# A change to a kernel

A Trainium2 kernel in Tile for eight cores. Each change is traced through the code before it is run; then its result is given, and at the end why.

## The inputs

From the reference program:

~~~python
D_MODEL = 1024
BATCH = 1
SEQ = 256
DEPTH = 2
N_EVEN = (DEPTH + 1) // 2
N_ODD = DEPTH // 2
D_FF = 2816
N_MOD = 9
EPS = 1e-6
ATT_HEADS = 4
ATT_QK_DIM = 64
ATT_V_DIM = 2 * ATT_QK_DIM
QK_COLS = ATT_HEADS * 2 * ATT_QK_DIM
ATT_WIDTH = ATT_HEADS * ATT_V_DIM
Q_BLOCK = 128
POOL_WINDOWS = (2, 4, 8, 16)
POOL_GROUPS = len(POOL_WINDOWS)
POOL_WIDTH = D_MODEL // 2
POOL_GROUP_DIM = POOL_WIDTH // POOL_GROUPS
AB_IN_WIDTH = 2 * QK_COLS + ATT_WIDTH + POOL_WIDTH
MIX_WIDTH = ATT_WIDTH + POOL_WIDTH
CONV_WIDTH = D_MODEL
CONV_K = 3
kernel_name = "hybrid_diffattn_pool_shortconv_macaron_adaln"
_drawn_inputs = setup_float32
def setup_float32(seed: int = 0) -> dict:
    key = jax.random.key(0)
    ks = jax.random.split(key, 24)
    f32 = jnp.float32
    def nrm(k, shape, scale):
        return jax.random.normal(k, shape, f32) * scale
    D = D_MODEL
    return {
        "x": nrm(ks[0], (BATCH, SEQ, D), 1.0),
        "c": nrm(ks[1], (BATCH, D), 1.0),
        "norm_g": 1.0 + nrm(ks[2], (DEPTH, 3, D), 0.05),
        "w_ada": nrm(ks[3], (DEPTH, D, N_MOD * D), D ** -0.5),
        "b_ada": nrm(ks[4], (DEPTH, N_MOD * D), 0.02),
        "ffn_wg": nrm(ks[5], (DEPTH, 2, D, D_FF), D ** -0.5),
        "ffn_wu": nrm(ks[6], (DEPTH, 2, D, D_FF), D ** -0.5),
        "ffn_wd": nrm(ks[7], (DEPTH, 2, D_FF, D), D_FF ** -0.5),
        "w_in_ab": nrm(ks[8], (N_EVEN, D, AB_IN_WIDTH), D ** -0.5),
        "qk_norm_g": 1.0 + nrm(ks[9], (N_EVEN, 2, ATT_QK_DIM), 0.05),
        "lambda_q1": nrm(ks[10], (N_EVEN, ATT_QK_DIM), 0.1),
        "lambda_k1": nrm(ks[11], (N_EVEN, ATT_QK_DIM), 0.1),
        "lambda_q2": nrm(ks[12], (N_EVEN, ATT_QK_DIM), 0.1),
        "lambda_k2": nrm(ks[13], (N_EVEN, ATT_QK_DIM), 0.1),
        "subln_g": 1.0 + nrm(ks[14], (N_EVEN, ATT_V_DIM), 0.05),
        "pool_w": nrm(ks[15], (N_EVEN, POOL_GROUPS, POOL_GROUP_DIM, POOL_GROUP_DIM), POOL_GROUP_DIM ** -0.5),
        "pool_scale": 1.0 + nrm(ks[16], (N_EVEN, POOL_WIDTH), 0.1),
        "w_out_ab": nrm(ks[17], (N_EVEN, MIX_WIDTH, D), MIX_WIDTH ** -0.5),
        "w_in_c": nrm(ks[18], (N_ODD, D, 3 * CONV_WIDTH), D ** -0.5),
        "conv_w": nrm(ks[19], (N_ODD, CONV_K, CONV_WIDTH), CONV_K ** -0.5),
        "w_out_c": nrm(ks[20], (N_ODD, CONV_WIDTH, D), CONV_WIDTH ** -0.5),
    }
def setup_float32(seed=0):
    import zlib
    import numpy as np
    out = dict(_drawn_inputs(seed))
    spreads = {}
    factors = {'qk_norm_g': 4.14, 'lambda_q1': 8.0, 'lambda_q2': 3.016, 'subln_g': 2.844}
    for name, (base, spread) in spreads.items():
        noise = np.random.default_rng([zlib.crc32(name.encode()), seed]).standard_normal(out[name].shape)
        drawn = base * np.exp(spread * noise) if base else spread * noise
        out[name] = __import__('jax').numpy.asarray(drawn.astype(out[name].dtype))
    for name, factor in factors.items():
        out[name] = (out[name] * factor).astype(out[name].dtype)
    return out
def setup_inputs():
    return {k: jnp.asarray(v).astype(jnp.bfloat16) for k, v in setup_float32(0).items()}
~~~

## The kernel

This version passes the check below. Parts that the changes do not touch are left out, as marked.

~~~python
import math
import numpy as np
import ml_dtypes
import concourse.bass as bass
from concourse import mybir
BF = mybir.dt.bfloat16
F32 = mybir.dt.float32
ALU = mybir.AluOpType
AF = mybir.ActivationFunctionType
AX = mybir.AxisListType
GROUPS = [list(range(8))]
ALL = ("core_a", "core_b", "hbm")
EPS = 1e-6
LAM_INIT = 0.8 - 0.6 * math.exp(-0.3 * 0)
NEG = -1e30
ENG = mybir.EngineType
C_MASK, C_MSA, C_MSB, C_MPB, C_BLK, C_STK, C_END = 0, 256, 320, 384, 448, 576, 640
def _const_tables():
    tab = np.zeros((8, 128, C_END), np.float32)
    p = np.arange(128)[:, None]
    for pid in range(8):
        h, j = pid // 2, pid % 2
# ... lines 23 to 48 left out
def kernel(tc, ins, outs):
# ... lines 50 to 54 left out
    with tc.sbuf_pool(name="wt", bufs=1) as W, tc.sbuf_pool(name="sb", bufs=2) as S, \
# ... lines 56 to 58 left out
        V, A, T, G = nc.vector, nc.scalar, nc.tensor, nc.gpsimd
# ... lines 60 to 62 left out
        bada = W.tile([18, 1024], BF, name="bada")
        pr1 = W.tile([32, 128], BF, name="pr1")
# ... lines 65 to 70 left out
        wa = [W.tile([128, 9216], BF, name=f"wa{l}") for l in range(2)]
        wg = {(l, f): W.tile([128, 8, 352], BF, name=f"wg{l}{f}") for l in range(2) for f in range(2)}
        wu = {(l, f): W.tile([128, 8, 352], BF, name=f"wu{l}{f}") for l in range(2) for f in range(2)}
        wd = {(l, f): W.tile([128, 3, 1024], BF, name=f"wd{l}{f}") for l in range(2) for f in range(2)}
        wqk = W.tile([128, 8, 2, 128], BF, name="wqk")
        wvu = W.tile([128, 8, 2, 128], BF, name="wvu")
        wpool = W.tile([128, 128], BF, name="wpool")
        woab = W.tile([128, 8, 128], BF, name="woab")
        wc = W.tile([128, 8, 3, 128], BF, name="wc")
        woc = W.tile([128, 8, 128], BF, name="woc")
        pieces = []
        def piece(us, out, in_, i=0):
            pieces.append((us, out, in_, i))
        def p_up(key, w, src):
            for q in range(4):
                piece(0.54, w[key][:, 2 * q:2 * q + 2, :],
                      ins[src][key[0], key[1], q * 256:q * 256 + 256].rearrange("(t p) n -> p t n", p=128))
        def p_dn(l, f):
            for k in range(3):
                rows = 128 if k < 2 else 96
                piece(0.78, wd[l, f][0:rows, k, :], ins["ffn_wd"][l, f, k * 128:k * 128 + rows])
        def p_ada(l, i0, i1):
            for i in range(i0, i1):
                piece(0.78, wa[l][:, i * 1024:i * 1024 + 1024],
                      ins["w_ada"][l, bass.ds(pid * 128, 128), i * 1024:i * 1024 + 1024], i)
# ... lines 96 to 100 left out
        def p_sq(dst, src):
            for q in range(2):
                piece(0.73, dst[:, 4 * q:4 * q + 4], src[:, 4 * q:4 * q + 4])
# ... lines 104 to 123 left out
        def feed(us, ev=None):
            bank[0] += us
            last[0] = ev
            while pieces and bank[0] > 0.3:
                t, out, in_, _ = pieces.pop(0)
                d = ld(out=out, in_=in_)
                if ev is not None:
                    tc.add_manual_dep(d.ins, ev.ins.name, sync_dep, reason="load pacing")
                bank[0] -= t
        def need(*tiles):
            def waiting():
                return any(p_[1].tensor is t_[:].tensor or p_[1].tensor.name == t_[:].tensor.name
                           for p_ in pieces for t_ in tiles)
            while waiting():
                feed(max(0.0, 0.31 - bank[0]), last[0])
        ad = A.dma_start
        c8 = W.tile([128, 8], BF, name="c8")
        ad(out=c8[:], in_=ins["c"].rearrange("o (p t) -> p (o t)", t=8))
        xr = W.tile([128, 2, 128], BF, name="xr")
        ad(out=xr[:], in_=ins["x"][0].rearrange("(b p) f -> p b f", p=128))
        idt = W.tile([128, 128], BF, name="idt")
        ad(out=idt[:], in_=id_d[:])
        pr2 = W.tile([32, 128], BF, name="pr2")
        V.memset(pr2[:], 0.0)
        w0c = W.tile([128, 8, 2, 128], BF, name="w0c")
# ... lines 149 to 154 left out
        ccol = W.tile([128, 1], BF, name="ccol")
        tab = W.tile([128, C_END], BF, name="tab")
# ... lines 157 to 159 left out
        def start_chain(n, ev=None):
            while len(chain) < n:
                t, out, in_, _ = pieces.pop(0)
                d = ld(out=out, in_=in_)
                if len(chain) >= 5:
                    tc.add_manual_dep(d.ins, chain[-4].ins.name, sync_dep, reason="load pacing")
                elif ev is not None:
                    tc.add_manual_dep(d.ins, ev.ins.name, sync_dep, reason="load pacing")
                chain.append(d)
        start_chain(2)
        def load_pr2():
            gd(out=pr2[0:3, :], in_=ins["conv_w"][0])
            gd(out=pr2[3:4, :], in_=ins["pool_scale"][:, :])
            gd(out=pr2[4:5, :], in_=ins["subln_g"][:, :])
            for s in range(2):
                gd(out=pr2[5:7, s * 64:s * 64 + 64], in_=ins["qk_norm_g"][0])
            for i, n in enumerate(("lambda_q1", "lambda_k1", "lambda_q2", "lambda_k2")):
                gd(out=pr2[7 + i:8 + i, 0:64], in_=ins[n][:, :])
        ident = idt[:]
        blk = tab[:, C_BLK:C_BLK + 128]
        wide = W.tile([128, 512], BF, name="wide")
        V.memset(wide[:], 1.0)
        ones = wide[:, 0:128]
        def warm(dst, n):
            d = dst.rearrange("p a b -> p (a b)") if len(dst.shape) == 3 else dst
            for _ in range(n):
                mm(d, ones, wide[:, 0:d.shape[1]], start=True, stop=True)
        negh = W.tile([128, 1], F32, name="negh")
        V.memset(negh[:], -0.5)
        epst = W.tile([128, 1], F32, name="epst")
        V.memset(epst[:], EPS)
        early = W.tile([128, 64], BF, name="early")
# ... lines 192 to 194 left out
        vbuf = W.tile([128, 258], BF, name="vbuf")
        V.memset(vbuf[:, 0:2], 0.0)
        coef = W.tile([128, 1], F32, name="coef")
        V.memset(coef[:], 1.0)
        class Exchange:
            def __init__(self, stream, dsts):
                self.cm = tc.collective(replica_groups=GROUPS, shared_outs=dsts, sems=len(dsts), stream=stream)
                self.cc, self.i = self.cm.__enter__(), 0
            def send(self, dst, src, kind, pattern):
                r = self.cc.sems[self.i]
                self.i += 1
                inc = self.cc.remote_dma_broadcast_einops(dst, src, remote_sem=r, **{kind: pattern})
                self.cc.wait_inc(r, inc, acquire=[dst])
                if self.i == len(self.cc.sems):
                    self.cm.__exit__(None, None, None)
        ex = [None]
        def allgather(dst, src):
            ex[0].send(dst, src, "repeat", "R p f -> S p R f")
        def alltoall(dst, src):
            ex[0].send(dst, src, "rearrange", "R p S f -> S p R f")
        def split(dst_hl, src):
            V.tensor_copy(dst_hl[0], src)
            V.tensor_tensor(dst_hl[1], src, dst_hl[0], ALU.subtract)
        spin = PU.tile([128, 512], F32, tag="u", name="spin")
        warm(spin[:], 6)
        cf = W.tile([128, 9], F32, name="cf")
        A.activation(cf[:, 0:8], c8[:], AF.Silu)
        chl = W.tile([128, 9, 2], BF, name="chl")
        split((chl[:, 0:8, 0], chl[:, 0:8, 1]), cf[:, 0:8])
        par = W.tile([128, 64], F32, name="par")
        identf = W.tile([128, 128], F32, name="identf")
        pt_ps = PM.tile([128, 32], BF, tag="m")
        x32 = W.tile([128, 2, 128], F32, name="x32")
        xps = [PM.tile([128, 128], BF, tag="m", name="xp") for hb in range(2)]
        for hb in range(2):
# ... lines 230 to 232 left out
        modv = [W.tile([128, 9], F32, name=f"modv{l}") for l in range(2)]
        avec, gvec, shv = {}, {}, {}
        def derive(l, i0, i1, tmp):
            def v0():
                V.tensor_tensor(modv[l][:, i0:i1], tmp, par[:, l * 9 + i0:l * 9 + i1], ALU.add)
            def v1():
                for s in range(3):
                    if i0 <= 3 * s + 2 < i1:
                        g = gvec[l, s] = W.tile([128, 1], F32, name=f"g{l}{s}")
                        V.tensor_scalar(g[:], modv[l][:, 3 * s + 2:3 * s + 3], 1.0 if s == 1 else 0.5, None, ALU.mult)
            def v15():
                for s in range(3):
                    if i0 <= 3 * s < i1:
                        v = shv[l, s] = W.tile([128, 2], BF, name=f"sh{l}{s}")
                        V.tensor_copy(v[:, 0:1], modv[l][:, 3 * s:3 * s + 1])
                for s in range(3):
                    if i0 <= 3 * s + 1 < i1:
                        a = avec[l, s] = W.tile([128, 1], F32, name=f"a{l}{s}")
                        V.scalar_tensor_tensor(a[:], modv[l][:, 3 * s + 1:3 * s + 2], 1.0,
                                               par[:, 18 + l * 3 + s:19 + l * 3 + s], ALU.add, ALU.mult)
                v2()
            def v2():
                for s in range(3):
                    if i0 <= 3 * s < i1:
                        v = shv[l, s]
                        V.tensor_tensor(v[:, 1:2], modv[l][:, 3 * s:3 * s + 1], v[:, 0:1], ALU.subtract)
            return [v0, v1, v15]
        def mods_mm(l, i0, i1):
            n = i1 - i0
            while any(p_[1].tensor.name == wa[l][:].tensor.name and p_[3] < i1 for p_ in pieces):
                feed(max(0.0, 0.31 - bank[0]), last[0])
            ps = PM.tile([128, 8, n, 2], F32, tag="m", name="mods")
            for i in range(n):
                for m in range(8):
                    col = (i0 + i) * 1024 + m * 128
                    mm(ps[:, m, i, :], wa[l][:, col:col + 128], chl[:, 8, :], start=True, stop=True)
            return ps
        def mods_pack(ps, dst, n):
            f = S.tile([128, 8, n], F32, tag=f"msum{n}", bufs=1, name="msum")
            V.tensor_reduce(f[:], ps[:], AX.X, ALU.add)
            V.tensor_copy(dst[:, :, 0:n], f[:])
            V.tensor_tensor(dst[:, :, n:2 * n], f[:], dst[:, :, 0:n], ALU.subtract)
        def mods_get(l, i0, i1, src):
            n = i1 - i0
            tmp = S.tile([128, n], F32, tag=f"mtmp{l}{i0}", bufs=1, name="mtmp")
            def v():
                V.tensor_reduce(tmp[:], src().rearrange("p s (z i) -> p i s z", z=2), AX.XY, ALU.add)
            return [v] + derive(l, i0, i1, tmp[:])
        ST = ("A", "B")
        class Half:
            pass
        nop = lambda: None
        hv = [Half(), Half()]
        for h_ in hv:
            h_.msg, h_.rn, h_.yq = None, [], []
        def open_ex(stream, what):
            dsts = []
            for w in what.split():
                if w[0] == "m":
                    dsts.append(mrcv[:])
                    continue
                h = hv["AB".index(w[1])]
                n = w[1]
                if w[0] == "r":
                    h.rn.append((S.tile([128, 8, 136], BF, tag="rcv" + n, name="rcv" + n), 128 + int(w[2:] or 0)))
                    dsts.append(h.rn[-1][0][:, :, 0:h.rn[-1][1]])
                elif w[0] == "y":
                    h.yq.append(S.tile([128, 8, 131], BF, tag="y" + n, name="y" + n))
                    dsts.append(h.yq[-1][:])
                else:
                    h.fin = S.tile([128, 8, 128], BF, tag="y" + n, name="fin" + n)
                    dsts.append(h.fin[:])
            ex[0] = Exchange(stream, dsts)
        def y_sq(hb):
            h = hv[hb]
            h.sq = S.tile([128, 128], BF, tag="sq", name="sq")
            A.activation(h.sq[:], x32[:, hb, :], AF.Square)
        def y_msg(hb, l, s, eng):
            h = hv[hb]
            if h.msg is None:
                h.msg = S.tile([128, 131], BF, tag=f"ymsg{hb}", name="ymsg")
            eng.tensor_copy(h.msg[:, 128:130], shv[l, s][:])
            return eng.tensor_scalar(h.msg[:, 0:128], x32[:, hb, :], avec[l, s][:], None, ALU.mult)
        def y_sum(hb):
            h = hv[hb]
            if h.msg is None:
                h.msg = S.tile([128, 131], BF, tag=f"ymsg{hb}", name="ymsg")
            sp = PM.tile([128, 1], F32, tag="m", name="sp")
            mm(sp[:], h.sq[:], ones[:, 0:1], start=True, stop=True)
            h.ssev = V.tensor_scalar(h.msg[:, 130:131], sp[:], 1.0 / 1024, EPS / 8, ALU.mult, ALU.add)
        def y_send(hb, us=1.5):
            h = hv[hb]
            h.yn = h.yq.pop(0)
            allgather(h.yn[:], h.msg[:])
            h.msg = None
            feed(us, h.ssev)
        def norm(hb):
            h = hv[hb]
            h.y = h.yn
            ss = S.tile([128, 1], F32, tag="ss")
            V.tensor_reduce(ss[:], h.y[:, :, 130], AX.X, ALU.add)
            h.rc = S.tile([128, 1], F32, tag=f"rc{hb}")
            nc.gpsimd.tensor_tensor(h.rc[:], ss[:], negh[:], ALU.pow)
        def norm_bcast(hb):
            h = hv[hb]
            rp = PM.tile([128, 128], F32, tag="m")
            mm(rp[:], h.rc[:].broadcast_to([128, 128]), identf[:], start=True, stop=True)
            h.rb = S.tile([128, 128], F32, tag=f"rb{hb}")
            A.copy(h.rb[:], rp[:])
        def rb2(hb, rows, n):
            return hv[hb].rb[0:rows].rearrange("p (o f) -> p o f", o=1).broadcast_to([rows, n, 128])
        bias_t = {(l, f): W.tile([128, 3, 2], F32, name=f"bu{l}{f}") for l in range(2) for f in range(2)}
        def up_mm(l, f, hb, mt, gi, alone=False):
            h = hv[hb]
            n = 130 if hb == 0 else 128
            rows = 128 if mt < 2 else 96
            if gi == 0:
                h.ps[mt] = PU.tile([128, 2, 132], F32, tag="u", name="ups")
            elif alone:
                h.ps[mt] = PM.tile([128, 2, 132], F32, tag="m", name="ups")
            w = (wg, wu)[gi][l, f]
            need(w)
            for k in range(8):
                mm(h.ps[mt][0:rows, 0 if alone else gi, 0:n], w[:, k, mt * 128:mt * 128 + rows], h.y[:, k, 0:n],
                   start=k == 0, stop=k == 7)
        def up_t(l, f, hb, mt, gi=None):
            h = hv[hb]
            rows = 128 if mt < 2 else 96
            b = bias_t[l, f]
            if gi != 1:
                h.t[mt] = S.tile([128, 2, 128], BF, tag="t", bufs=3, name="t")
                h.sg[mt] = S.tile([128, 128], BF, tag="sg", bufs=3, name="sg")
            t, ps = h.t[mt], h.ps[mt]
            def silu():
                A.activation(h.sg[mt][0:rows], t[0:rows, 0, :], AF.Silu, bias=b[0:rows, mt, 0:1])
            if gi is None:
                if hb == 0:
                    V.tensor_reduce(b[0:rows, mt, :], ps[0:rows, :, 128:130], AX.X, ALU.add)
                V.tensor_tensor(t[0:rows], ps[0:rows, :, 0:128], rb2(hb, rows, 2), ALU.mult)
                silu()
            else:
                if hb == 0:
                    V.tensor_reduce(b[0:rows, mt, gi:gi + 1], ps[0:rows, 0, 128:130], AX.X, ALU.add)
                V.tensor_tensor(t[0:rows, gi, :], ps[0:rows, 0, 0:128], h.rb[0:rows], ALU.mult)
                if gi == 0:
                    silu()
        def up_act(l, f, hb, mt):
            h = hv[hb]
            rows = 128 if mt < 2 else 96
            V.scalar_tensor_tensor(h.act[0:rows, mt, :], h.t[mt][0:rows, 1, :], bias_t[l, f][0:rows, mt, 1:2],
                                   h.sg[mt][0:rows], ALU.add, ALU.mult)
        def down(l, f, hb, mods=None, ysum=lambda: None, ysend=lambda: None, nxt=None, us=2.3, late=lambda: None, mods_late=False):
            h = hv[hb]
            w = wd[l, f]
            need(w)
            n = 2 * (mods[2] - mods[1]) if mods else 0
            snd = S.tile([128, 8, 136], BF, tag=f"snd{hb}")
            dn = [PD.tile([128, 4, 128], F32, tag=f"d{q}", name=f"d{q}") for q in range(2)]
            ysum()
            ysend()
            if mods and not mods_late:
                mp = mods_mm(*mods)
            for ks in ((0, 1), (2,)):
                for m in range(8):
                    for k in ks:
                        rows = 128 if k < 2 else 96
                        mm(dn[m // 4][:, m % 4, :], w[0:rows, k, m * 128:m * 128 + 128], h.act[0:rows, k, :],
                           start=k == 0 and m % 4 == 0, stop=k == 2, skip_group_check=True)
                if k == 1:
                    if mods_late:
                        mp = mods_mm(*mods)
                    up_t(l, f, hb, 2, 1)
                    up_act(l, f, hb, 2)
                    late()
                    if mods:
                        mods_pack(mp, snd[:, :, 128:128 + n], n // 2)
            V.tensor_copy(snd[:, 0:4, 0:128], dn[0][:])
            ev = A.copy(snd[:, 4:8, 0:128], dn[1][:])
            if nxt is not None:
                norm(nxt)
            h.rcv, w_ = h.rn.pop(0)
            assert w_ == 128 + n
            alltoall(h.rcv[:, :, 0:128 + n], snd[:, :, 0:128 + n])
            feed(us, ev)
        def update(l, s, hb, ps):
            V.scalar_tensor_tensor(x32[:, hb, :], ps, gvec[l, s][:], x32[:, hb, :], ALU.mult, ALU.add)
        def reduce(hb):
            h = hv[hb]
            h.ups = PM.tile([128, 512], F32, tag="m", name="rd")
            for r in range(8):
                mm(h.ups[:, 0:128], ident, h.rcv[:, r, 0:128], start=r == 0, stop=r == 7)
        def ffn_half(l, f, hb, red, upd, ym, ysum, ysend, opn, g_first=False, mods=None, get=(), hooks=(), nxt=None, us=2.3, late=lambda: None):
            h = hv[hb]
            h.ps, h.t, h.sg = [None] * 3, [None] * 3, [None] * 3
            h.act = S.tile([128, 3, 128], BF, tag=f"act{hb}")
            hooks, get = list(hooks) + [nop] * 4, list(get) + [nop] * 5
            if g_first:
                norm(hb)
                for mt in range(3):
                    up_mm(l, f, hb, mt, 0)
                norm_bcast(hb)
                hooks[0]()
                for mt in range(3):
                    if mt == 2:
                        up_t(l, f, hb, 2, 0)
                    up_mm(l, f, hb, mt, 1, mt == 2)
                    if mt < 2:
                        up_t(l, f, hb, mt)
                    if mt == 1:
                        up_act(l, f, hb, 0)
                up_act(l, f, hb, 1)
                down(l, f, hb, mods, nxt=nxt, us=us, mods_late=True)
                return
            up_mm(l, f, hb, 0, 0)
            hooks[0]()
            up_mm(l, f, hb, 0, 1)
            hooks[1]()
            norm_bcast(hb)
            hooks[3]()
            up_t(l, f, hb, 0)
            up_mm(l, f, hb, 1, 0)
            hooks[2]()
            up_mm(l, f, hb, 1, 1)
            get[0]()
            red()
            up_t(l, f, hb, 1)
            get[1]()
            up_act(l, f, hb, 0)
            get[2]()
            upd()
            up_act(l, f, hb, 1)
            up_mm(l, f, hb, 2, 0)
            up_t(l, f, hb, 2, 0)
            get[3]()
            ym()
            up_mm(l, f, hb, 2, 1, True)
            down(l, f, hb, mods, ysum, lambda: (ysend(), opn()), nxt, us, late)
        kt = W.tile([128, 2, 128], F32, name="kt")
        vt = W.tile([128, 2, 2, 128], BF, name="vt")
        bqk = W.tile([128, 2], F32, name="bqk")
        bv = W.tile([128, 1], F32, name="bv")
        lam1 = W.tile([128, 1], F32, name="lam1")
        lps = W.tile([128, 2], F32, name="lps")
        le = W.tile([128, 2], F32, name="le")
        gg = W.tile([128, 1], F32, name="gg")
        gs = W.tile([128, 1], F32, name="gs")
        def mix_params1():
            p2 = PM.tile([128, 32], BF, tag="m")
            T.transpose(p2[:], pr2[:], ident[0:32, 0:32])
            V.tensor_copy(par[:, 32:64], p2[:])
            pl = S.tile([128, 2], BF, tag="lam", bufs=1)
            lv = par[:, 39:43].rearrange("p (a b) -> p a b", b=2)
            V.tensor_tensor(pl[:], lv[:, :, 0], lv[:, :, 1], ALU.mult)
            V.tensor_tensor(gg[:], par[:, 37:38], par[:, 38:39], ALU.mult)
            V.tensor_scalar(gs[:], par[:, 36:37], 1.0 - LAM_INIT, None, ALU.mult)
            return pl
        def mix_params1b(pl):
            lp = PM.tile([128, 2], F32, tag="m")
            mm(lp[:], ones, pl[:], start=True, stop=True)
            V.tensor_copy(lps[:], lp[:])
        def mix_params2():
            A.preload_act_table_set("natural_log_exp_and_others")
            A.activation(le[:], lps[:], AF.Exp)
        def mix_params3():
            V.scalar_tensor_tensor(coef[64:128], le[64:128, 1:2], -LAM_INIT, le[64:128, 0:1], ALU.add, ALU.subtract)
            V.tensor_tensor(lam1[:], le[:, 1:2], le[:, 0:1], ALU.subtract)
            V.tensor_scalar(lam1[:], lam1[:], 1.0 - LAM_INIT, None, ALU.add)
        def rs_ln(ss_ps, n, cols, tag):
            lnv = S.tile([128, cols], F32, tag=f"ln{tag}", name="lnv")
            A.activation(lnv[:], ss_ps, AF.Ln, scale=1.0 / n, bias=epst[:])
            return lnv
        def rs_exp(lnv, cols, tag):
            r = S.tile([128, cols], F32, tag=f"rs{tag}", name="rsv")
            A.activation(r[:], lnv[:], AF.Exp, scale=-0.5)
            return r
        def ab_qk(hb, ci, k0=0, k1=8):
            h = hv[hb]
            n = 130 if hb == 0 else 128
            need(wqk, wvu, wpool, tab)
            if ci == 1 and k0 == 0:
                h.qk = PU.tile([128, 2, 132], F32, tag="u", name="qk")
                if hb == 0:
                    warm(h.qk[:], 2)
            for k in range(k0, k1):
                mm(h.qk[:, ci, 0:n], wqk[:, k, ci, :], h.y[:, k, 0:n], start=k == 0, stop=k == 7)
        def ab_vu(hb):
            h = hv[hb]
            h.vu = PU.tile([128, 256], F32, tag="u", name="vu")
            for k in range(8):
                mm(h.vu[:], h.y[:, k, 0:128], wvu[:, k].rearrange("p c n -> p (c n)"), start=k == 0, stop=k == 7)
        def ab_bias_mm():
            h = hv[0]
            h.bps = PM.tile([128, 2], F32, tag="m", name="bps")
            for k in range(8):
                mm(h.bps[:], wvu[:, k, 0, :], h.y[:, k, 128:130], start=k == 0, stop=k == 7)
        def ab_bias():
            V.tensor_reduce(bv[:], hv[0].bps[:], AX.X, ALU.add)
            V.tensor_tensor(bv[:], bv[:], lam1[:], ALU.mult)
        def ab_t(hb):
            h = hv[hb]
            if hb == 0:
                V.tensor_reduce(bqk[:], h.qk[:, :, 128:130], AX.X, ALU.add)
            t = h.qt = S.tile([128, 2, 128], F32, tag="qkt", name="qkt")
            feed((2.8, 0)[hb], V.tensor_tensor(t[:], h.qk[:, :, 0:128], rb2(hb, 128, 2), ALU.mult))
            h.sqk = S.tile([128, 192], BF, tag="sqk", name="sqk")
            h.tq = S.tile([128, 64], F32, tag="tq", name="tq")
            A.activation(h.sqk[:, 64:192], t[:, 1, :], AF.Square, bias=bqk[:, 1:2])
            V.tensor_scalar(h.tq[:], t[:, 0, bass.ds(j64, 64)], bqk[:, 0:1], None, ALU.add)
            A.activation(h.sqk[:, 0:64], h.tq[:], AF.Square)
        def ab_rs(hb, n):
            h = hv[hb]
            sp = fill("m", 192, n, "spq")
            mm(sp, blk, h.sqk[:], start=True, stop=True)
            h.rq = rs_exp(rs_ln(sp, 64, 192, "qk"), 192, "qk")
        def ab_qkn(hb):
            h = hv[hb]
            h.qh = S.tile([128, 64], F32, tag="qh", name="qh")
            V.scalar_tensor_tensor(kt[:, hb, :], h.qt[:, 1, :], bqk[:, 1:2], h.rq[:, 64:192], ALU.add, ALU.mult)
            V.scalar_tensor_tensor(h.qh[:], h.tq[:], gg[:], h.rq[:, 0:64], ALU.mult, ALU.mult)
        def ab_v(hb):
            h = hv[hb]
            V.tensor_scalar(vt[:, hb].rearrange("p c n -> p (c n)"), h.vu[:], h.rc[:], None, ALU.mult)
        def ab_sc(hb, n=0):
            h = hv[hb]
            nk = (hb + 1) * 128
            h.sc = fill("m", nk, n, "sc")
            ktf = kt[:].rearrange("p b n -> p (b n)")
            for s in range(2):
                rr = slice(64 * s, 64 * s + 64)
                mm(h.sc[rr, :], h.qh[rr, :], ktf[rr, 0:nk], start=True, stop=True)
        def ab_sm(hb):
            h = hv[hb]
            nk = (hb + 1) * 128
            sm = S.tile([128, nk], F32, tag=f"sm{hb}", name="sm")
            nmx = S.tile([128, 1], F32, tag="nmx", name="nmx")
            V.tensor_tensor_reduce(sm[:], h.sc, tab[:, C_MASK + 256 - nk:C_MASK + 256], -0.125, 3e38,
                                   ALU.add, ALU.min, nmx[:])
            h.pe = S.tile([128, nk], F32, tag=f"pe{hb}", name="pe")
            h.den = S.tile([128, 1], F32, tag=f"den{hb}", name="den")
            A.activation(h.pe[:], sm[:], AF.Exp, bias=nmx[:], scale=-1.0, accum_out=h.den[:])
        def ab_cm(hb):
            h = hv[hb]
            rd = S.tile([128, 1], F32, tag="rd", name="rden")
            V.reciprocal(rd[:], h.den[:])
            h.cm = S.tile([128, 64], F32, tag="cm", name="cm")
            ev = V.tensor_scalar(h.cm[:], tab[:, C_STK:C_STK + 64], rd[:], coef[:], ALU.mult, ALU.mult)
            feed((0.5, 0)[hb], ev)
        def ab_pool1(hb, n=0):
            h = hv[hb]
            h.omsg = S.tile([128, 128], BF, tag=f"omsg{hb}", name="omsg")
            h.dp = fill("m", 64, n, "dp")
            if hb == 0:
                mm(h.dp, vt[:, 0, 1, :], tab[:, C_MSA:C_MSA + 64], start=True, stop=True)
            else:
                mm(h.dp, vt[:, 0, 1, :], tab[:, C_MPB:C_MPB + 64], start=True, stop=False)
                mm(h.dp, vt[:, 1, 1, :], tab[:, C_MSB:C_MSB + 64], start=False, stop=True)
        def ab_pool2(hb):
            h = hv[hb]
            h.ds = S.tile([128, 64], BF, tag="ds", name="ds")
            V.tensor_copy(h.ds[:], h.dp)
        def ab_pool3(hb):
            h = hv[hb]
            h.pp = PM.tile([128, 64], F32, tag="m", name="pp")
            mm(h.pp[:], wpool[:], h.ds[:], start=True, stop=True)
        def ab_pool4(hb):
            h = hv[hb]
            V.tensor_scalar(h.omsg[:, 64:128], h.pp[:], par[:, 35:36], None, ALU.mult)
        def ab_wp(hb, n):
            h = hv[hb]
            wp = fill("m", 128, n, "wp").rearrange("p (a b) -> p a b", b=64)
            for b in range(hb + 1):
                mm(wp[:, b, :], h.pe[:, b * 128:b * 128 + 128], h.cm[:], start=True, stop=True)
            h.wt = S.tile([128, 2, 64], BF, tag="wt", name="wt")
            V.tensor_copy(h.wt[:, 0:hb + 1, :], wp[:, 0:hb + 1, :])
        def ab_op(hb):
            h = hv[hb]
            op = PM.tile([128, 64], F32, tag="m", name="op")
            for b in range(hb + 1):
                mm(op[:], vt[:, b, 0, :], h.wt[:, b, :], start=b == 0, stop=b == hb)
            h.so = S.tile([128, 64], BF, tag="so", name="so")
            A.activation(h.so[:], op[:], AF.Square, bias=bv[:])
            h.og = S.tile([128, 64], F32, tag="og", name="og")
            V.tensor_scalar(h.og[:], op[:], bv[:], gs[:], ALU.add, ALU.mult)
        def ab_sp2(hb):
            h = hv[hb]
            sp2 = PM.tile([128, 64], F32, tag="m", name="sp2")
            mm(sp2[:], ones, h.so[:], start=True, stop=True)
            h.lno = rs_ln(sp2[:], 128, 64, "o")
        def ab_omsg(hb, us):
            h = hv[hb]
            ro = rs_exp(h.lno, 64, "o")
            ev = V.tensor_tensor(h.omsg[:, 0:64], h.og[:], ro[:], ALU.mult)
            h.rcv = h.rn.pop(0)[0]
            allgather(h.rcv[:, :, 0:128], h.omsg[:])
            feed(us, ev)
        def ab_out2(hb):
            h = hv[hb]
            need(woab)
            h.ups = PM.tile([128, 512], F32, tag="m", name="rd")
            for k in range(8):
                part, hd = k // 4, k % 4
                mm(h.ups[:, 0:128], woab[:, k, :], h.rcv[:, 2 * hd:2 * hd + 2, part * 64:part * 64 + 64],
                   start=k == 0, stop=k == 7)
        bc = W.tile([128, 3], F32, name="bc")
        dcw = W.tile([128, 3, 128], BF, name="dcw")
        def c_params():
            for jj in range(3):
                V.tensor_scalar(dcw[:, jj, :], ident, par[:, 32 + jj:33 + jj], None, ALU.mult)
        def c_proj(hb):
            h = hv[hb]
            n = 130 if hb == 0 else 128
            need(wc)
            h.cps = []
            for gi, grp in enumerate(((1, 2), (0,))):
                ps = PU.tile([128, 2, 132], F32, tag="u", name="cps")
                if gi == 0:
                    warm(ps[:], 2)
                h.cps.append(ps)
                for q, ci in enumerate(grp):
                    for k in range(8):
                        mm(ps[:, q, 0:n], wc[:, k, ci, :], h.y[:, k, 0:n], start=k == 0, stop=k == 7)
                if gi == 0:
                    norm_bcast(hb)
        def c_t(hb, gi):
            h = hv[hb]
            ps, g0, ng = ((h.cps[0], 1, 2), (h.cps[1], 0, 1))[gi]
            if gi == 0:
                h.ct = S.tile([128, 3, 128], F32, tag="ct", name="ct")
            if hb == 0:
                V.tensor_reduce(bc[:, g0:g0 + ng], ps[:, 0:ng, 128:130], AX.X, ALU.add)
            V.tensor_tensor(h.ct[:, g0:g0 + ng, :], ps[:, 0:ng, 0:128], rb2(hb, 128, ng), ALU.mult)
            if gi == 0:
                h.xi = S.tile([128, 128], F32, tag="cxi", name="cxi")
                A.activation(h.xi[:], h.ct[:, 2, :], AF.Identity, bias=bc[:, 2:3])
        def c_v(hb):
            h = hv[hb]
            o = 2 + hb * 128
            V.scalar_tensor_tensor(vbuf[:, o:o + 128], h.ct[:, 1, :], bc[:, 1:2], h.xi[:], ALU.add, ALU.mult)
        def c_conv(hb):
            h = hv[hb]
            h.cv = PM.tile([128, 128], F32, tag="m", name="cv")
            o = hb * 128
            for jj in range(3):
                mm(h.cv[:], dcw[:, jj, :], vbuf[:, o + jj:o + jj + 128], start=jj == 0, stop=jj == 2)
        def c_omsg(hb):
            h = hv[hb]
            h.omsg = S.tile([128, 128], BF, tag=f"omsg{hb}", name="omsg")
            ev = V.scalar_tensor_tensor(h.omsg[:], h.ct[:, 0, :], bc[:, 0:1], h.cv[:], ALU.add, ALU.mult)
            h.rcv = h.rn.pop(0)[0]
            allgather(h.rcv[:, :, 0:128], h.omsg[:])
            feed(2.5, ev)
        def c_out(hb):
            h = hv[hb]
            h.ups = PM.tile([128, 512], F32, tag="m", name="rd")
            for k in range(8):
                need(woc)
                mm(h.ups[:, 0:128], woc[:, k, :], h.rcv[:, k, 0:128], start=k == 0, stop=k == 7)
        dgl = W.tile([128, 128], BF, name="dgl")
        def final(hb, n):
            h = hv[hb]
            ps = fill("m", 128, n, "fps")
            mm(ps, x32[:, hb, :], identf[:], start=True, stop=False)
            for r in range(8):
                mm(ps, h.rcv[:, r, 0:128], dgl[:], start=False, stop=r == 7)
            msg = S.tile([128, 128], BF, tag=f"omsg{hb}")
            V.tensor_copy(msg[:], ps)
            allgather(h.fin[:], msg[:])
            ld(out=outs[0][0, hb * 128:hb * 128 + 128, :], in_=h.fin[:].rearrange("p r f -> p (r f)"))
        class steps:
            def __init__(self, l, s, hb, mm_=reduce, eng=G):
                nl, ns = (l, s + 1) if s < 2 else (l + 1, 0)
                self.red = lambda: mm_(hb)
                def upd():
                    update(l, s, hb, hv[hb].ups[:, 0:128])
                    y_sq(hb)
                self.upd = upd
                self.ym = lambda: y_msg(hb, nl, ns, eng)
                self.ysum = lambda: y_sum(hb)
                self.ysend = lambda: y_send(hb)
            def all(self):
                return self.red, self.upd, self.ym, self.ysum, self.ysend
        def rget(l, i0, i1, hb):
            h = hv[hb]
            return mods_get(l, i0, i1, lambda: h.rcv[:, :, 128:128 + 2 * (i1 - i0)])
        mrcv = S.tile([128, 8, 8], BF, tag="mrcv", bufs=1)
        msnd = S.tile([128, 8, 8], BF, tag="msnd", bufs=1)
        def OE(stream, what):
            return lambda: open_ex(stream, what)
        def fill(tag, cols, n, name):
            t = PM.tile([128, 512], F32, tag=tag, name=name)
            warm(t[:], n)
            return t[:, 0:cols]
        open_ex("P", "yA yB")
        m0 = PU.tile([128, 2, 2], F32, tag="u")
        for hb in range(2):
            y_sq(hb)
        load_pr2()
        warm(spin[:], 2)
        for hb in range(2):
            y_sum(hb)
        T.transpose(pt_ps[:], pr1[:], ident[0:32, 0:32])
        V.tensor_copy(par[:, 0:32], pt_ps[:])
        for i in range(2):
            for t in range(8):
                mm(m0[:, i, :], w0c[:, t, i, :], chl[:, t, :], start=t == 0, stop=t == 7)
            if i == 0:
                warm(spin[:], 2)
        ms0 = S.tile([128, 2], F32, tag="ms0", bufs=1)
        V.tensor_reduce(ms0[:], m0[:], AX.X, ALU.add)
        for v in derive(0, 0, 2, ms0[:]):
            v()
        for hb in range(2):
            ev = y_msg(hb, 0, 0, V)
            if hb == 0:
                start_chain(23, ev)
            y_send(hb, 0)
        def h00():
            A.activation(cf[:, 8:9], ccol[:], AF.Silu)
            split((chl[:, 8:9, 0], chl[:, 8:9, 1]), cf[:, 8:9])
        warm(spin[:], 5)
        open_ex("Q", "rA6 yA")
        ffn_half(0, 0, 0, nop, nop, nop, nop, nop, nop, g_first=True, mods=(0, 2, 5), nxt=1, us=3.0, hooks=(h00,))
        pl_ = []
        def h01():
            pl_.append(mix_params1())
        def h02():
            mix_params1b(pl_[0])
        ffn_half(0, 0, 1, *steps(0, 0, 0).all(), OE("P", "rB yB m rA yA"), get=rget(0, 2, 5, 0), nxt=0, us=2.6, hooks=(h01, nop, h02), late=mix_params2)
        ab_qk(0, 1)
        ab_qk(0, 0)
        norm_bcast(0)
        ab_vu(0)
        ab_t(0)
        ab_bias_mm()
        mix_params3()
        ab_rs(0, 2)
        ab_bias()
        ab_v(0)
        sB = steps(0, 0, 1)
        sB.red()
        sB.upd()
        sB.ym()
        ab_qkn(0)
        ab_pool1(0)
        ab_sc(0, 2)
        sB.ysum()
        y_send(1, 2.7)
        ab_sm(0)
        ab_pool2(0)
        ab_pool3(0)
        mp = mods_mm(0, 5, 9)
        ab_cm(0)
        ab_pool4(0)
        norm(1)
        ab_wp(0, 2)
        mods_pack(mp, msnd[:], 4)
        alltoall(mrcv[:], msnd[:])
        ab_qk(1, 1, 0, 4)
        ab_op(0)
        ab_qk(1, 1, 4, 8)
        ab_sp2(0)
        ab_qk(1, 0)
        ab_omsg(0, 2.0)
        norm_bcast(1)
        ab_vu(1)
        ab_t(1)
        ab_v(1)
        ab_rs(1, 2)
        for v in mods_get(0, 5, 9, lambda: mrcv[:]):
            v()
        ab_qkn(1)
        sA = steps(0, 1, 0, ab_out2)
        sA.red()
        ab_sc(1)
        ab_pool1(1)
        sA.upd()
        sA.ym()
        sA.ysum()
        y_send(0, 2.0)
        open_ex("Q", "rB yB")
        ab_sm(1)
        ab_pool2(1)
        ab_pool3(1)
        ab_cm(1)
        ab_pool4(1)
        ab_wp(1, 2)
        norm(0)
        def h0():
            ab_op(1)
        def h1():
            ab_sp2(1)
            ab_omsg(1, 2.3)
        def h3():
            A.preload_act_table_set("silu_and_others")
        ffn_half(0, 1, 0, *steps(0, 1, 1, ab_out2).all(), OE("P", "rA6 yA"), mods=(1, 0, 3), hooks=(h0, h1, nop, h3), nxt=1)
        ffn_half(0, 1, 1, *steps(0, 2, 0).all(), OE("Q", "rB yB"), get=rget(1, 0, 3, 0), nxt=0)
        ffn_half(1, 0, 0, *steps(0, 2, 1).all(), OE("P", "rA4 yA"), mods=(1, 3, 5), nxt=1)
        ffn_half(1, 0, 1, *steps(1, 0, 0).all(), OE("Q", "rB8 rA yB yA"), mods=(1, 5, 9), get=rget(1, 3, 5, 0), nxt=0)
        c_proj(0)
        c_params()
        sB = steps(1, 0, 1)
        gB = rget(1, 5, 9, 1)
        c_t(0, 0)
        sB.red()
        c_t(0, 1)
        c_v(0)
        sB.upd()
        sB.ym()
        c_conv(0)
        sB.ysum()
        c_omsg(0)
        y_send(1, 2.0)
        for v in gB:
            v()
        V.tensor_scalar(dgl[:], ident, gvec[1, 2][:], None, ALU.mult)
        sA = steps(1, 1, 0, c_out)
        sA.red()
        sA.upd()
        sA.ym()
        sA.ysum()
        norm(1)
        c_proj(1)
        y_send(0, 2.0)
        open_ex("P", "rB yB")
        c_t(1, 0)
        c_t(1, 1)
        c_v(1)
        norm(0)
        def c1():
            c_conv(1)
            c_omsg(1)
        ffn_half(1, 1, 0, *steps(1, 1, 1, c_out).all(), OE("Q", "rA fA rB fB"), nxt=1, hooks=(c1,))
        ffn_half(1, 1, 1, lambda: final(0, 0), nop, nop, nop, nop, nop)
        final(1, 5)
        assert not pieces
~~~

## The check

Each version is built for the chip and then run in the instruction-level simulator with its race detector on. The run must end, and the outputs must be finite and agree with the reference within bounds. A version can fail by a data race, a semaphore race, a deadlock, NaN or inf, wrong values, a read of memory that it has not written, or a refusal by the build. The simulator fills memory that was never written with NaN and refuses most reads of bytes that still belong to an earlier tile. Tile gives a tile its slot at its first write; tiles of one tag take their slots in the order in which the code first writes them, while other ready work may be reordered; a deadlock over slots is found when the kernel is built. The race detector takes semaphore waits and drains, with what follows from them, as order. Queue order serves between TensorE's matmuls and transposes, except in the row-tile case below; on another engine it does not order a compute instruction's write after an earlier compute instruction's read, whatever the distance. It also counts as data races, when nothing orders them, two engines on one PSUM bank and 32-partition quadrant, reads included; two matmuls from different row tiles of one tiling mode into one bank and quadrant; and two Pool instructions in which different Q7 cores both read or both write the same 16 partitions, the cores being counted from each operand's start partition. A wait on an engine's compute instruction covers its earlier compute instructions. Most reads of SBUF or PSUM bytes last written under another tensor's name are refused, padding included.

## Change 1, to the kernel above

~~~diff
--- before.py
+++ after.py
@@ -399,15 +399,16 @@
                         mm(dn[m // 4][:, m % 4, :], w[0:rows, k, m * 128:m * 128 + 128], h.act[0:rows, k, :],
                            start=k == 0 and m % 4 == 0, stop=k == 2, skip_group_check=True)
                 if k == 1:
-                    if mods_late:
-                        mp = mods_mm(*mods)
                     up_t(l, f, hb, 2, 1)
                     up_act(l, f, hb, 2)
                     late()
-                    if mods:
+                    if mods and not mods_late:
                         mods_pack(mp, snd[:, :, 128:128 + n], n // 2)
             V.tensor_copy(snd[:, 0:4, 0:128], dn[0][:])
             ev = A.copy(snd[:, 4:8, 0:128], dn[1][:])
+            if mods_late:
+                mp = mods_mm(*mods)
+                mods_pack(mp, snd[:, :, 128:128 + n], n // 2)
             if nxt is not None:
                 norm(nxt)
             h.rcv, w_ = h.rn.pop(0)
@@ -460,11 +461,11 @@
             up_act(l, f, hb, 0)
             get[2]()
             upd()
+            get[3]()
+            ym()
             up_act(l, f, hb, 1)
             up_mm(l, f, hb, 2, 0)
             up_t(l, f, hb, 2, 0)
-            get[3]()
-            ym()
             up_mm(l, f, hb, 2, 1, True)
             down(l, f, hb, mods, ysum, lambda: (ysend(), opn()), nxt, us, late)
         kt = W.tile([128, 2, 128], F32, name="kt")
@@ -511,14 +512,13 @@
             need(wqk, wvu, wpool, tab)
             if ci == 1 and k0 == 0:
                 h.qk = PU.tile([128, 2, 132], F32, tag="u", name="qk")
-                if hb == 0:
-                    warm(h.qk[:], 2)
             for k in range(k0, k1):
                 mm(h.qk[:, ci, 0:n], wqk[:, k, ci, :], h.y[:, k, 0:n], start=k == 0, stop=k == 7)
-        def ab_vu(hb):
-            h = hv[hb]
-            h.vu = PU.tile([128, 256], F32, tag="u", name="vu")
-            for k in range(8):
+        def ab_vu(hb, k0=0, k1=8):
+            h = hv[hb]
+            if k0 == 0:
+                h.vu = PU.tile([128, 256], F32, tag="u", name="vu")
+            for k in range(k0, k1):
                 mm(h.vu[:], h.y[:, k, 0:128], wvu[:, k].rearrange("p c n -> p (c n)"), start=k == 0, stop=k == 7)
         def ab_bias_mm():
             h = hv[0]
@@ -533,7 +533,7 @@
             if hb == 0:
                 V.tensor_reduce(bqk[:], h.qk[:, :, 128:130], AX.X, ALU.add)
             t = h.qt = S.tile([128, 2, 128], F32, tag="qkt", name="qkt")
-            feed((2.8, 0)[hb], V.tensor_tensor(t[:], h.qk[:, :, 0:128], rb2(hb, 128, 2), ALU.mult))
+            V.tensor_tensor(t[:], h.qk[:, :, 0:128], rb2(hb, 128, 2), ALU.mult)
             h.sqk = S.tile([128, 192], BF, tag="sqk", name="sqk")
             h.tq = S.tile([128, 64], F32, tag="tq", name="tq")
             A.activation(h.sqk[:, 64:192], t[:, 1, :], AF.Square, bias=bqk[:, 1:2])
@@ -565,8 +565,9 @@
             nk = (hb + 1) * 128
             sm = S.tile([128, nk], F32, tag=f"sm{hb}", name="sm")
             nmx = S.tile([128, 1], F32, tag="nmx", name="nmx")
-            V.tensor_tensor_reduce(sm[:], h.sc, tab[:, C_MASK + 256 - nk:C_MASK + 256], -0.125, 3e38,
-                                   ALU.add, ALU.min, nmx[:])
+            ev = V.tensor_tensor_reduce(sm[:], h.sc, tab[:, C_MASK + 256 - nk:C_MASK + 256], -0.125, 3e38,
+                                        ALU.add, ALU.min, nmx[:])
+            feed((2.8, 0)[hb], ev)
             h.pe = S.tile([128, nk], F32, tag=f"pe{hb}", name="pe")
             h.den = S.tile([128, 1], F32, tag=f"den{hb}", name="den")
             A.activation(h.pe[:], sm[:], AF.Exp, bias=nmx[:], scale=-1.0, accum_out=h.den[:])
@@ -575,8 +576,7 @@
             rd = S.tile([128, 1], F32, tag="rd", name="rden")
             V.reciprocal(rd[:], h.den[:])
             h.cm = S.tile([128, 64], F32, tag="cm", name="cm")
-            ev = V.tensor_scalar(h.cm[:], tab[:, C_STK:C_STK + 64], rd[:], coef[:], ALU.mult, ALU.mult)
-            feed((0.5, 0)[hb], ev)
+            V.tensor_scalar(h.cm[:], tab[:, C_STK:C_STK + 64], rd[:], coef[:], ALU.mult, ALU.mult)
         def ab_pool1(hb, n=0):
             h = hv[hb]
             h.omsg = S.tile([128, 128], BF, tag=f"omsg{hb}", name="omsg")
@@ -617,11 +617,16 @@
             h = hv[hb]
             sp2 = PM.tile([128, 64], F32, tag="m", name="sp2")
             mm(sp2[:], ones, h.so[:], start=True, stop=True)
-            h.lno = rs_ln(sp2[:], 128, 64, "o")
+            if hb == 0:
+                h.ro = rs_exp(rs_ln(sp2[:], 128, 64, "o"), 64, "o")
+            else:
+                mo = S.tile([128, 64], F32, tag="mo", name="mo")
+                V.tensor_scalar(mo[:], sp2[:], 1.0 / 128, EPS, ALU.mult, ALU.add)
+                h.ro = S.tile([128, 64], F32, tag="rso", name="rsv")
+                G.tensor_tensor(h.ro[:], mo[:], negh[:].broadcast_to([128, 64]), ALU.pow)
         def ab_omsg(hb, us):
             h = hv[hb]
-            ro = rs_exp(h.lno, 64, "o")
-            ev = V.tensor_tensor(h.omsg[:, 0:64], h.og[:], ro[:], ALU.mult)
+            ev = V.tensor_tensor(h.omsg[:, 0:64], h.og[:], h.ro[:], ALU.mult)
             h.rcv = h.rn.pop(0)[0]
             allgather(h.rcv[:, :, 0:128], h.omsg[:])
             feed(us, ev)
@@ -638,21 +643,22 @@
         def c_params():
             for jj in range(3):
                 V.tensor_scalar(dcw[:, jj, :], ident, par[:, 32 + jj:33 + jj], None, ALU.mult)
-        def c_proj(hb):
+        def c_proj(hb, mid=nop):
             h = hv[hb]
             n = 130 if hb == 0 else 128
             need(wc)
             h.cps = []
             for gi, grp in enumerate(((1, 2), (0,))):
                 ps = PU.tile([128, 2, 132], F32, tag="u", name="cps")
-                if gi == 0:
-                    warm(ps[:], 2)
                 h.cps.append(ps)
                 for q, ci in enumerate(grp):
                     for k in range(8):
+                        if q == 1 and k == 4:
+                            norm_bcast(hb)
                         mm(ps[:, q, 0:n], wc[:, k, ci, :], h.y[:, k, 0:n], start=k == 0, stop=k == 7)
-                if gi == 0:
-                    norm_bcast(hb)
+                    if q == 0:
+                        mid()
+                        mid = nop
         def c_t(hb, gi):
             h = hv[hb]
             ps, g0, ng = ((h.cps[0], 1, 2), (h.cps[1], 0, 1))[gi]
@@ -684,6 +690,8 @@
         def c_out(hb):
             h = hv[hb]
             h.ups = PM.tile([128, 512], F32, tag="m", name="rd")
+            if hb == 0:
+                warm(h.ups[:], 5)
             for k in range(8):
                 need(woc)
                 mm(h.ups[:, 0:128], woc[:, k, :], h.rcv[:, k, 0:128], start=k == 0, stop=k == 7)
@@ -757,102 +765,101 @@
             pl_.append(mix_params1())
         def h02():
             mix_params1b(pl_[0])
-        ffn_half(0, 0, 1, *steps(0, 0, 0).all(), OE("P", "rB yB m rA yA"), get=rget(0, 2, 5, 0), nxt=0, us=2.6, hooks=(h01, nop, h02), late=mix_params2)
+        ffn_half(0, 0, 1, *steps(0, 0, 0, eng=V).all(), OE("P", "rB yB m rA yA"), get=rget(0, 2, 5, 0), nxt=0, us=2.6, hooks=(h01, nop, h02), late=mix_params2)
         ab_qk(0, 1)
-        ab_qk(0, 0)
+        ab_qk(0, 0, 0, 4)
         norm_bcast(0)
+        ab_qk(0, 0, 4, 8)
         ab_vu(0)
+        ab_bias_mm()
         ab_t(0)
-        ab_bias_mm()
         mix_params3()
-        ab_rs(0, 2)
-        ab_bias()
-        ab_v(0)
         sB = steps(0, 0, 1)
         sB.red()
         sB.upd()
         sB.ym()
+        ab_rs(0, 0)
+        ab_bias()
+        ab_v(0)
+        sB.ysum()
+        y_send(1, 2.8)
         ab_qkn(0)
         ab_pool1(0)
         ab_sc(0, 2)
-        sB.ysum()
-        y_send(1, 2.7)
         ab_sm(0)
         ab_pool2(0)
+        norm(1)
+        ab_qk(1, 1)
         ab_pool3(0)
+        ab_qk(1, 0)
+        norm_bcast(1)
+        ab_cm(0)
+        ab_wp(0, 0)
         mp = mods_mm(0, 5, 9)
-        ab_cm(0)
         ab_pool4(0)
-        norm(1)
-        ab_wp(0, 2)
         mods_pack(mp, msnd[:], 4)
         alltoall(mrcv[:], msnd[:])
-        ab_qk(1, 1, 0, 4)
         ab_op(0)
-        ab_qk(1, 1, 4, 8)
+        ab_vu(1, 0, 4)
         ab_sp2(0)
-        ab_qk(1, 0)
+        ab_vu(1, 4, 8)
+        ab_t(1)
         ab_omsg(0, 2.0)
-        norm_bcast(1)
-        ab_vu(1)
-        ab_t(1)
         ab_v(1)
-        ab_rs(1, 2)
+        ab_rs(1, 0)
         for v in mods_get(0, 5, 9, lambda: mrcv[:]):
             v()
         ab_qkn(1)
-        sA = steps(0, 1, 0, ab_out2)
+        sA = steps(0, 1, 0, ab_out2, V)
         sA.red()
-        ab_sc(1)
         ab_pool1(1)
         sA.upd()
         sA.ym()
+        ab_pool2(1)
         sA.ysum()
         y_send(0, 2.0)
         open_ex("Q", "rB yB")
+        ab_sc(1)
         ab_sm(1)
-        ab_pool2(1)
         ab_pool3(1)
+        ab_pool4(1)
         ab_cm(1)
-        ab_pool4(1)
-        ab_wp(1, 2)
+        A.preload_act_table_set("silu_and_others")
         norm(0)
         def h0():
+            ab_wp(1, 0)
+        def h1():
             ab_op(1)
-        def h1():
+        def h2():
             ab_sp2(1)
             ab_omsg(1, 2.3)
-        def h3():
-            A.preload_act_table_set("silu_and_others")
-        ffn_half(0, 1, 0, *steps(0, 1, 1, ab_out2).all(), OE("P", "rA6 yA"), mods=(1, 0, 3), hooks=(h0, h1, nop, h3), nxt=1)
+        ffn_half(0, 1, 0, *steps(0, 1, 1, ab_out2).all(), OE("P", "rA6 yA"), mods=(1, 0, 3), hooks=(h0, h1, h2), nxt=1)
         ffn_half(0, 1, 1, *steps(0, 2, 0).all(), OE("Q", "rB yB"), get=rget(1, 0, 3, 0), nxt=0)
         ffn_half(1, 0, 0, *steps(0, 2, 1).all(), OE("P", "rA4 yA"), mods=(1, 3, 5), nxt=1)
         ffn_half(1, 0, 1, *steps(1, 0, 0).all(), OE("Q", "rB8 rA yB yA"), mods=(1, 5, 9), get=rget(1, 3, 5, 0), nxt=0)
         c_proj(0)
         c_params()
-        sB = steps(1, 0, 1)
+        sB = steps(1, 0, 1, eng=V)
         gB = rget(1, 5, 9, 1)
         c_t(0, 0)
         sB.red()
         c_t(0, 1)
         c_v(0)
         sB.upd()
+        c_conv(0)
+        c_omsg(0)
         sB.ym()
-        c_conv(0)
         sB.ysum()
-        c_omsg(0)
         y_send(1, 2.0)
         for v in gB:
             v()
         V.tensor_scalar(dgl[:], ident, gvec[1, 2][:], None, ALU.mult)
-        sA = steps(1, 1, 0, c_out)
+        sA = steps(1, 1, 0, c_out, V)
         sA.red()
         sA.upd()
         sA.ym()
-        sA.ysum()
-        norm(1)
-        c_proj(1)
-        y_send(0, 2.0)
+        hv[1].y = hv[1].yn
+        c_proj(1, lambda: (sA.ysum(), y_send(0, 2.0), norm(1)))
         open_ex("P", "rB yB")
         c_t(1, 0)
         c_t(1, 1)
~~~

### Trace

1. The hunks, in order.
 - `down`: the late `mods_mm`/`mods_pack` pair moves behind the two `snd` copies (PM tag "m", `snd[:, :, 128:134]`).
 - `ffn_half`: `get[3]()` and `ym()` move ahead of `up_act(l, f, hb, 1)`.
 - `ab_qk`: `warm` on the "u" tile is dropped. `ab_vu`: gains a k range.
 - `ab_t`/`ab_sm`/`ab_cm`: `feed` moves and shrinks.
 - `ab_sp2`/`ab_omsg`: `h.ro`; for half 1 a Pool `pow` replaces Ln/Exp, with new tag "mo".
 - `c_proj`: `mid` callback, `norm_bcast` inside the k loop, `warm` dropped. `c_out`: `warm(h.ups[:], 5)`.
 - Main body: `eng=V` in three `steps`, the attention sequence reordered, `y_send(0)` and `norm(1)` put inside `c_proj(1)`, the silu preload earlier.

2. Late mods. Only the `g_first` call passes `mods_late=True`, with mods (0, 2, 5): n = 6. `V.tensor_copy(snd[:, 0:4, 0:128]…)` and `A.copy(snd[:, 4:8, 0:128]…)` fill columns 0–127, then `mods_pack` fills 128–133. `alltoall` sends 0:134, and the assert compares w_ = 128 + 6 from "rA6". Other calls with mods keep `mods and not mods_late`, with mp set before the loop. `chl[:, 8, :]` comes from h00, traced much earlier. Every byte sent has a writer.

3. Does `ym` run before `avec`/`shv` exist? `mods_get` returns [v, v0, v1, v15], so get[2] is v1 (gvec, used by `upd`) and get[3] is v15 (shv, avec). New order: get[2], upd, get[3], ym. For `rget(0,2,5)`: gvec[0,0], shv[0,1], avec[0,1]; `steps(0,0,0)` needs exactly these. Closed.

4. Does any read depend on the dropped `warm`? For half 0, qk columns 0–129 of both ci are written by eight matmuls each, and `ab_t` reads 0:128 and 128:130. For half 1 only 0:128 is written and read. The same holds for `cps`. ci=1 finishes all eight matmuls before ci=0 opens with start, so clearing the bank's bits harms no open group. That matters because the Trainium skill's PSUM page says a first matmul clears bits for the whole bank, not the data. The split `ab_qk(0, 0, 0, 4)` / norm_bcast / `(0, 0, 4, 8)` puts the broadcast into an "m" tile, a different bank. `ab_vu(1, 0, 4)` creates the tile and `(1, 4, 8)` reuses `h.vu`, start at k=0 and stop at k=7.
   `fill(…, 0, …)` leaves the rest unwritten: spq writes 192 columns and reads 192; wp for hb 0 writes and copies one block of 64, for hb 1 both.

5. Is there a slot deadlock in "m" or "u"? The pool sizes are in left-out lines. PD needs two tags; `g_first` holds three "u" tiles at once. In trace order, the live "m" tiles are:
 - bps with rd (2); after upd, bps with spq (2); then sp (1).
 - dp with sc (2); pp with rp (2), pp with wp (2), pp with mods (2).
 - op, then sp2, singly.
 - Half 1: spq, rd with dp (2), sp, sc, pp, then wp, op, rp, sp2, rd inside the ffn.
   The old order held pp with mods and then wp opened after pp closed, so mods with wp: also 2. In `down`, alone-ups, sp and mods make 3 in the unchanged non-late path, so 2 fits. "u": qk(0) is last read in `ab_t(0)`, vu(0) in `ab_v(0)`, both before `ab_qk(1, 1)`; then qk(1) and vu(1) make 2. `c_proj` holds two. No tile waits on a later one.

6. Do sends still match their semaphores? `send` takes `sems[self.i]` in call order, and the buffers are popped per half. "rB yB m rA yA": down(B), y_send(1), alltoall(mrcv), ab_omsg(0), y_send(0): same. "rB yB": ab_omsg(1) in h2, y_send(1) in down. "rB8 rA yB yA": down, c_omsg(0), y_send(1), then y_send(0) within `mid`; `open_ex("P", "rB yB")` follows c_proj(1). Each exchange exits on its last send before the next opens.

7. `c_proj(1, mid)`. `hv[1].y = hv[1].yn` supplies y for the first eight matmuls. `mid()` runs after q=0 of gi=0 and is then nop, so ysum, send and norm run once. `norm(1)` sets `h.rc`; `norm_bcast` comes at q=1, k=4 of gi=0, after it, and gi=1 has no q=1. For half 0 norm came from `nxt=0`. `c_t` then finds `h.rb`. `sA.ysum` reads `h.sq` of half 0; no other "sq" tile is created in between.

8. Half 1's `ab_sp2`. `mo` = sp2/128 + EPS, read by VectorE from PSUM, written to SBUF F32. Pool reads `mo` and `negh` broadcast to [128, 64], both SBUF, so the rule that GpSimd cannot touch PSUM is kept. mean^-0.5 equals exp(-0.5·ln(sp2/128 + EPS)), the old value with bias `epst` = EPS. "rso" has the same shape and dtype as in `rs_exp`. `mo` adds 512 bytes with two buffers: small. All Pool operands start at partition 0, so the core mapping is one-to-one.

9. Activation tables. After `A.preload_act_table_set("silu_and_others")` the attention half has only Square and copies left; its last Exp is in `ab_sm(1)`, traced before. No Ln/Exp of half 1 remains. Were preload and Exp swapped by scheduling? How a preload is ordered is not in the printed lines, but the old preload likewise followed an Exp in the stream.

10. Other moved reads. h0, h1, h2 run wp, op, sp2 and omsg before `red` = ab_out2(1), which reads the `h.rcv` set in `ab_omsg(1)`. `ab_pool1(1)` follows `ab_v(1)`, so `vt[:, 1]` is written; omsg[:, 64:128] from `ab_pool4(1)` precedes the send. `gB` reads `hv[1].rcv`, still rB8, since no half-1 pop intervenes, and precedes `sA.upd`, which needs gvec[1,1].
    `c_out` warm writes 512 columns with closed groups, then k=0 starts afresh on 0:128.

11. Loads. Feed credit falls by about 0.4, but `need` and `mods_mm` pop whatever is missing, so `assert not pieces` still rests on weights each demanded by name. A paced load waits only on an already traced event, so no cycle arises. The handle returned by `tensor_tensor_reduce` is used as `ev.ins`; its form is unseen, and None would merely drop the pacing.

12. Weighing: no place leads to a failure. The riskiest new access is the early read of `hv[1].yn` by `c_proj(1)` before `norm(1)`; `hv[1].y = hv[1].yn` together with `wait_inc(r, inc, acquire=[dst])` in the earlier `y_send(1, 2.0)` closes it. A pass is the expected result, with the unseen pool sizes and handle type as the remaining doubt.

Verdict before the run: it passes the check (chance of passing: 84 in 100).

### Result

The version passed the check.

## Why change 1 passed

A near version deadlocked:

~~~text
concourse.bass_interp.DeadlockException: Deadlock detected!
Tile ups_335 (needed by I-336, InstMatmult from kernel.py::356) is waiting for a slot of tag 'u' of pool 'pu' (bufs=3); all of that tag's slots are held by spin_173, ups_317, ups_326.
If the tiles on a line above must be live at the same time, raise bufs= for their tag or give some of them another tag.
Core 0, ins I-337, InstMatmult from kernel.py::356 deadlocked waiting for instruction I-336, InstMatmult from kernel.py::356 to start in instruction I-337
Core 0, ins I-338, InstMatmult from kernel.py::356 deadlocked waiting for instruction I-337, InstMatmult from kernel.py::356 to start in instruction I-338
[cut]
~~~

From that version to this one:

~~~diff
--- before.py
+++ after.py
@@ -691,4 +691,6 @@
             h = hv[hb]
             h.ups = PM.tile([128, 512], F32, tag="m", name="rd")
+            if hb == 0:
+                warm(h.ups[:], 5)
             for k in range(8):
                 need(woc)
@@ -854,5 +856,4 @@
         V.tensor_scalar(dgl[:], ident, gvec[1, 2][:], None, ALU.mult)
         sA = steps(1, 1, 0, c_out, V)
-        warm(spin[:], 5)
         sA.red()
         sA.upd()
~~~

The easiest place to break is the choice of tile for the added warming matmuls. A tile gives its slot back only after its last accessor. In this version the last use of `spin`, a "u" tile, is `warm(spin[:], 5)` just before the first `ffn_half`. That call takes `g_first`, and its loop `for mt in range(3): up_mm(l, f, hb, mt, 0)` needs three "u" tiles at once, before any reader frees one. The message gives the pool as bufs=3, so all three slots must be free of `spin`.

The near version also warmed `spin` after `c_proj(0)`, before `sA.red()`. `spin_173` therefore could not give its slot back before that late warming. `ups_317` and `ups_326`, likely mt 0 and 1 of that call, held the other two, and `ups_335` waited for a slot whose release lay far behind it in the code. Here the warming goes into `c_out` as `warm(h.ups[:], 5)`, on the "m" tile that the following eight matmuls write anyway. No old tile stays alive and no extra one is opened. The k=0 matmul has `start=k == 0`, so the warming values in columns 0:128 are overwritten. That bufs=3 and the deadlock come from the message; the lifetimes come from the code.

On a chip. No chip run of this version is shown, and a pass in the simulator leaves that open.

The trace in hindsight. Two counts are false, though neither bears on the outcome. Step 1 speaks of `eng=V` in three `steps`, but the diff gives V to four: (0, 0, 0), (0, 1, 0), (1, 0, 1) and (1, 1, 0). Step 5 lets alone-ups, sp and mods make 3 in `down`, but `y_sum` reads sp before `mods_mm` opens its tile, so in the order of the code two are live, as many as its other "m" counts. Step 5 came nearest to the cause: it notes that `g_first` "holds three "u" tiles at once", yet never asks when `spin` is released, and the pool size it lacked is 3 for "u", as the message prints. Step 10 closes the `c_out` warming for values only, not for the tile's lifetime. So the outcome was reached without naming the tightest point. Step 5's counts for "m" rested on an unseen pool size; the pass shows that these slots suffice. The pass does not tell in which order step 9's preload and the Exp ran, only that no check failed over it. Nor does it tell whether step 11's handle from `tensor_tensor_reduce` is a usable event or None, only that the code with it builds.

To carry over. When warming matmuls are added late in a Tile kernel, check which tile they write: reusing an early tile keeps its slot until then, so count that tag's slots at the point where the most tiles of the tag are live in between.
